# A change to a kernel

A Trainium2 kernel in raw Bass. Each change is traced through the code before it is run; then its result is given, and at the end why.

## The inputs

From the reference program:

~~~python
D_MODEL = 1024
BATCH = 1
SEQ = 1024
DEPTH = 1
CONV_WIDTH = 4
RMS_EPS = 1e-6
LRU_WIDTH = D_MODEL
LRU_HEADS = 16
LRU_HEAD_DIM = LRU_WIDTH // LRU_HEADS
LRU_C = 8.0
SSD_INNER = 2 * D_MODEL
SSD_HEAD_DIM = 64
SSD_HEADS = SSD_INNER // SSD_HEAD_DIM
SSD_GROUPS = 4
SSD_HEADS_PER_GROUP = SSD_HEADS // SSD_GROUPS
SSD_STATE = 128
SSD_CHUNK = 128
SSD_CONV_DIM = SSD_INNER + 2 * SSD_GROUPS * SSD_STATE
PEER_HEADS = 8
PEER_KEYS = 128
PEER_EXPERTS = PEER_KEYS * PEER_KEYS
PEER_TOPK = 16
PEER_QUERY_DIM = 256
PEER_HALF = PEER_QUERY_DIM // 2
PEER_TOKEN_BLOCK = 128
IN_DIM = LRU_WIDTH + SSD_INNER + SSD_CONV_DIM + SSD_HEADS + 2 * D_MODEL
kernel_name = 'hybrid_rglru_ssd_peer_block'
~~~

The reference program's inputs, by name, type and shape:

~~~text
x: float32 [1, 1024, 1024]
c: float32 [1, 1024]
w_ada: float32 [1, 1024, 6144]
b_ada: float32 [1, 6144]
norm_pre_mix: float32 [1, 1024]
norm_post_mix: float32 [1, 1024]
norm_pre_ffn: float32 [1, 1024]
norm_post_ffn: float32 [1, 1024]
w_in: float32 [1, 1024, 8224]
lru_conv_w: float32 [1, 4, 1024]
lru_conv_b: float32 [1, 1024]
lru_wa: float32 [1, 16, 64, 64]
lru_ba: float32 [1, 1024]
lru_wx: float32 [1, 16, 64, 64]
lru_bx: float32 [1, 1024]
lru_lambda: float32 [1, 1024]
ssd_conv_w: float32 [1, 4, 3072]
ssd_conv_b: float32 [1, 3072]
ssd_dt_bias: float32 [1, 32]
ssd_a_log: float32 [1, 32]
ssd_d: float32 [1, 32]
ssd_norm_w: float32 [1, 2048]
w_lru_out: float32 [1, 1024, 1024]
w_ssd_out: float32 [1, 2048, 1024]
w_o: float32 [1, 1024, 1024]
peer_wq: float32 [1, 1024, 2048]
peer_sub_keys: float32 [1, 8, 2, 128, 128]
peer_down: float32 [1, 16384, 1024]
peer_up: float32 [1, 16384, 1024]
~~~

## The kernel

This version passes the check below. Parts that the changes do not touch are left out, as marked.

~~~python
from contextlib import ExitStack
import concourse.bass as bass
from concourse import mybir
F32 = mybir.dt.float32
F32R = mybir.dt.float32r
BF16 = mybir.dt.bfloat16
U32 = mybir.dt.uint32
ALU = mybir.AluOpType
ACT = mybir.ActivationFunctionType
AX = mybir.AxisListType
P = 128
T = 1024
TB = T // P
TH = 512
D = 1024
# ... lines 16 to 29 left out
NA = 3
# ... lines 31 to 44 left out
class Machine:
    def __init__(self, nc, stack):
        self.nc, self.stack = nc, stack
        self.phase_sems = []
    def sb(self, stack, name, shape, dt=F32):
        return stack.enter_context(self.nc.sbuf_tensor(name, shape, dt))
    def ps(self, stack, name, shape, dt=F32):
        return stack.enter_context(self.nc.psum_tensor(name, shape, dt))
    def kept_sem(self, name):
        return self.stack.enter_context(self.nc.semaphore(name))
    def sem(self, name):
        self.phase_sems.append(self.nc.alloc_semaphore(name))
        return self.phase_sems[-1]
# ... lines 58 to 62 left out
def vectors_and_norm(m, inp, keep):
    nc = m.nc
    with ExitStack() as st:
# ... lines 66 to 120 left out
        with nc.Block() as block:
            @block.sync
            def _(sp):
# ... lines 124 to 137 left out
                for n in range(FIRST):
                    piece(n)
                    for t in (2 * n, 2 * n + 1):
                        sp.dma_start(x_in[:, t, :], inp["x"][0, t * P:(t + 1) * P, :]).then_inc(x_loaded[t // 2], 16)
                for g, (seg, norm) in enumerate(((2, "norm_post_mix"), (5, "norm_post_ffn"))):
                    sp.dma_start(gate_rows[:, g, :], inp["b_ada"][0, seg * D:(seg + 1) * D].partition_broadcast(P)
                                 ).then_inc(row_vecs_loaded, 16)
                    sp.dma_start(norm_rows[:, g, :], inp[norm][0].partition_broadcast(P)).then_inc(row_vecs_loaded, 16)
# ... lines 146 to 162 left out
            def _(act):
# ... lines 164 to 170 left out
                act.activation(std[:], ssq[:], ACT.Sqrt, bias=eps[:], scale=1.0 / D).then_inc(std_ready, 1)
                for n in range(TURNS):
                    k, half = divmod(n, 2)
                    act.wait_ge(full_ready, n + 1)
                    act.copy(hT[0][:, k, half * TH:(half + 1) * TH], h_full[:, n % 2, :]).then_inc(hi_ready, 1)
# ... lines 176 to 237 left out
            def _(pe):
# ... lines 239 to 263 left out
                pe.wait_ge(xn_ready, TB)
# ... lines 265 to 278 left out
def wait_from(eng, sem, value):
    if not isinstance(value, int) or value > 0:
        eng.wait_ge(sem, value)
# ... lines 282 to 284 left out
    for sem in sems:
# ... lines 286 to 288 left out
def project_in(m, inp, keep, scratch):
# ... lines 290 to 297 left out
    with ExitStack() as st:
# ... lines 299 to 328 left out
        exp_done, v_done, sqrt_done = m.sem("lru_exp_tanh"), m.sem("lru_v_done"), m.sem("lru_sqrt_done")
# ... lines 330 to 343 left out
        with nc.Block() as block:
            @block.sync
            def _(sp):
                sp.dma_start(dt_raw[:], inp["w_in"][0, :, COL_DT:COL_DT + SH].rearrange("(k p) n -> p k n", p=P)
                             ).then_inc(small_loaded, 16)
                sp.dma_start(dt_bias[:], inp["ssd_dt_bias"][0].partition_broadcast(P)).then_inc(small_loaded, 16)
                def load(col):
                    def body(i, u):
                        wait_from(sp, lo_done, i - 1)
                        sp.dma_start(w_raw[:, u], w_in(col, i)).then_inc(w_loaded[u], 16)
                    return body
# ... lines 355 to 365 left out
            def _(pool):
# ... lines 367 to 373 left out
                def cut(i, u, seg=0):
                    pool.wait_ge(w_loaded[u], of_buffer(i, u) + 16)
                    wait_from(pool, mm_done, i - 1)
                    alone(pool, pool_passed)
                    pool.tensor_copy(w_hi[:, u], w_raw[:, u]).then_inc(hi_done, 1)
                    pool.wait_ge(hi_done, i + 1)
                    pool.tensor_tensor(w_lo[:, u], w_raw[:, u], w_hi[:, u].bitcast(F32), ALU.subtract
                                       ).then_inc(lo_done, 1)
# ... lines 382 to 439 left out
            def _(act):
# ... lines 441 to 443 left out
                act.copy(fin[0:SH, 0, :], ps_g[0:SH].rearrange("p a b -> p (a b)")).then_inc(dt_done, 1)
# ... lines 445 to 450 left out
                def conv(i, u, seg):
                    act.wait_ge(mm_done, i + 1)
                    wait_from(act, conv_step, i * 4 - 4)
                    act.copy(pre[:, u, CW - 1:], ps[u][:].rearrange("p h n -> p (h n)")).then_inc(evac_done, 1)
                    if seg == 1:
# ... lines 456 to 459 left out
                        act.dma_start(scratch["xbc"][bass.ds((i - B_XBC) * P, P), :], fin[:, u]).then_inc(stored[u], 16)
# ... lines 461 to 468 left out
                def lru(j, q):
                    if q < 2:
                        act.wait_ge(lru_mm, j * 2 + q + 2)
                        if q == 0:
                            act.wait_ge(ix_done, j + 1)
                            act.wait_ge(exp_done, j * 2 + 1)
# ... lines 475 to 478 left out
                    if q == 1:
# ... lines 480 to 482 left out
                        act.activation(a_[:], r_[:], ACT.Exp, scale=sp_out[:, bass.ds(j, 1)]).then_inc(exp_done, 1)
                        act.activation(th[:], r_[:], ACT.Tanh, scale=sp_in[:, bass.ds(j, 1)]).then_inc(exp_done, 1)
# ... lines 485 to 487 left out
                    if q == 3:
                        act.wait_ge(scan_done, j + 2)
                        act.dma_start(scratch["y_lru"][bass.ds(j * P, P), :], hl[:]).then_inc(h_stored, 16)
# ... lines 491 to 498 left out
            def _(dve):
# ... lines 500 to 503 left out
                dve.tensor_tensor(sp_in[:, KD:].rearrange("p (t h) -> p t h", h=SH),
                                  ps_dt[:, 0:TB * SH].rearrange("p (t h) -> p t h", h=SH),
                                  dt_bias[:].unsqueeze(1).to_broadcast([P, TB, SH]), ALU.add).then_inc(sp_dve, 1)
# ... lines 507 to 545 left out
                with dve.Fori(0, KD) as j:
                    dve.wait_ge(exp_done, j * 2 + 3)
# ... lines 548 to 556 left out
def ssd(m, inp, keep, scratch):
# ... lines 558 to 564 left out
    with ExitStack() as st:
# ... lines 566 to 594 left out
        ps_s = m.ps(st, "p2_s", [P, 512])
        ps_y = m.ps(st, "p2_y", [P, 512])
        ps_q = m.ps(st, "p2_q", [P, 512])
        loaded = [m.sem(f"chunk_loaded{i}") for i in range(2)]
# ... lines 599 to 609 left out
        def heads(ap):
# ... lines 611 to 616 left out
        with nc.Block() as block:
            @block.sync
            def _(sp):
                sp.dma_start(a_row[:], inp["ssd_a_log"][0].partition_broadcast(P)).then_inc(rows_loaded, 16)
                sp.dma_start(d_row[:], inp["ssd_d"][0].partition_broadcast(P)).then_inc(rows_loaded, 16)
                def load(c, u):
                    wait_from(sp, yg_done, c * 4 - 4)
                    sp.dma_start(xbc[:, u], scratch["xbc"].rearrange("(k p) t -> p k t", p=P)[:, :, bass.ds(c * P, P)]
                                 ).then_inc(loaded[u], 16)
                    sp.dma_start(zc[:, u], scratch["z"].rearrange("(k p) t -> p k t", p=P)[:, :, bass.ds(c * P, P)]
                                 ).then_inc(loaded[u], 16)
# ... lines 628 to 668 left out
            def _(pe):
# ... lines 670 to 677 left out
                def turn(c, u, g):
                    n = c * 4 + g
                    if g == 0:
                        pe.wait_ge(loaded[u], of_buffer(c, u) * 2 + 32)
# ... lines 682 to 706 left out
                def multiply(c, u, g):
# ... lines 708 to 711 left out
                    pe.matmul(ps_s[:], bt[:, v], xdd[:, v], start=True, stop=True).then_inc(state_mm, 1)
# ... lines 713 to 749 left out
            def _(act):
# ... lines 751 to 757 left out
                def step(c, u, g):
# ... lines 759 to 762 left out
                    act.copy(xt[:, v], ps_x[:]).then_inc(xt_done, 1)
# ... lines 764 to 781 left out
                def keep_sum(c, g):
                    act.wait_ge(ss_done, c * 4 + g + 1)
                    alone(act, act_passed)
                    act.copy(token_slice(ss_all, g, 1, c).rearrange("p o t -> p (o t)"), ps_q[:, 0:P]).then_inc(ss_kept, 1)
# ... lines 786 to 790 left out
            def _(dve):
# ... lines 792 to 828 left out
                def add_state(c, u, g):
                    n = c * 4 + g
                    dve.wait_ge(state_mm, n + 1)
                    dve.tensor_tensor(state[:, g], state_dec[:], ps_s[:], ALU.add).then_inc(state_done, 1)
# ... lines 833 to 858 left out
def merge(m, inp, keep, scratch):
# ... lines 860 to 866 left out
    with ExitStack() as st:
# ... lines 868 to 887 left out
        def stages(eng, start, step, early=None):
# ... lines 889 to 900 left out
        with nc.Block() as block:
            @block.sync
            def _(sp):
# ... lines 904 to 910 left out
                def step(q, half, kind, gg, j):
# ... lines 912 to 915 left out
                    w = inp["w_lru_out"][0] if kind == 0 else inp["w_ssd_out"][0, (kind - 1) * D:kind * D, :]
# ... lines 917 to 922 left out
                    sp.dma_start(gates[:, j], scratch["gates"][bass.ds(n * P + min(kind, 1) * D, P),
                                                               half * TH:(half + 1) * TH]).then_inc(g_loaded[j], 16)
                    if q == STAGES - 2:
                        sp.dma_start(w_o[:, bass.ds(n, 1), :].rearrange("p o d -> p (o d)").bitcast(F32),
                                     inp["w_o"][0, bass.ds(n * P, P), :]).then_inc(w_o_loaded, 16)
                for n in range(KD):
                    sp.dma_start(first_raw[:, n], scratch["y_lru"][n * P:(n + 1) * P, 0:TH]).then_inc(first_loaded[n], 16)
# ... lines 930 to 942 left out
            def _(act):
                def high(q, n, j):
                    s = n + q * KD
                    half, kind = divmod(q, KINDS)
                    if isinstance(s, int):
                        act.wait_ge(first_loaded[n], 16)
                    elif kind == 0:
# ... lines 950 to 953 left out
                    src = first_raw[:, n] if isinstance(s, int) else y_raw[:, j]
                    act.copy(y_hi[q % 2][:, bass.ds(n, 1), :].rearrange("p o t -> p (o t)"), src).then_inc(y_hi_done, 1)
                def cut(q, half, kind, gg, j):
                    u, b = j % 2, gg * 4 + (q * KD + j)
                    act.wait_ge(w_loaded[u], (b - u) * 8 + 16)
                    act.wait_ge(mm_done, b + 1)
                    act.copy(w_hi[:, j], w_raw[:, u]).then_inc(hi_done, 1)
# ... lines 961 to 976 left out
                stages(act, start, step, early=cut)
            @block.vector
            def _(dve):
                ahead(dve, y_lo_done, part_done, by=4)
                ahead(dve, add_done)
                def low(q, n, j):
                    s = n + q * KD
                    at = lambda ap: ap[q % 2][:, bass.ds(n, 1), :].rearrange("p o t -> p (o t)")
                    src = first_raw[:, n] if isinstance(s, int) else y_raw[:, j]
# ... lines 986 to 1051 left out
def post_mix(m, inp, keep, scratch):
    nc = m.nc
    ident, mod, gate_rows = keep["ident"], keep["mod"], keep["gate_rows"]
    DH = D // 2
    with ExitStack() as st:
        mg = [m.sb(st, "merged_hi", [P, KD, T], F32R), keep["merged_lo"]]
        wo = [m.sb(st, "w_o_hi", [P, KD, D], F32R), keep["w_o"]]
        x_in = m.sb(st, "x_res", [P, 2, D])
        junk = m.sb(st, "pm_square", [P, D])
        x1 = m.sb(st, "x1_sb", [P, 2, D])
        xn = m.sb(st, "x1_normed", [P, D])
        h2 = m.sb(st, "h2_sb", [P, 2, KD, P])
        stat = m.sb(st, "pm_stat", [P, TB, 2, 3])
# ... lines 1065 to 1074 left out
        def slices():
            for n in range(2 * KD):
                which, k = n % 2, n // 2
                yield n, which, k
        def low(eng, which, k):
            hi, lo = (mg, wo)[which]
            eng.wait_ge(hi_done, 2 * k + which + 1)
            eng.tensor_tensor(lo[:, k, :], lo[:, k, :].bitcast(F32), hi[:, k, :].bitcast(F32), ALU.subtract
                              ).then_inc(lo_done[which], 1)
        with nc.Block() as block:
            @block.sync
            def _(sp):
                def load_x(t):
                    sp.dma_start(x_in[:, t % 2], inp["x"][0, t * P:(t + 1) * P, :]).then_inc(x_loaded[t % 2], 16)
                load_x(0)
                load_x(1)
                for t in range(TB):
                    sp.wait_ge(x1_done, t + 1)
                    sp.dma_start(scratch["x1"][t * P:(t + 1) * P, :], x1[:, t % 2]).then_inc(stored[t % 2], 16)
                    if t + 2 < TB:
                        load_x(t + 2)
                    sp.wait_ge(h2_done, KD * (t + 1))
                    sp.dma_start(scratch["h2"].rearrange("(k p) t -> p k t", p=P)[:, :, t * P:(t + 1) * P],
                                 h2[:, t % 2]).then_inc(h_stored[t % 2], 16)
                for u in range(2):
                    sp.wait_ge(stored[u], 8 * TB)
                    sp.wait_ge(h_stored[u], 8 * TB)
# ... lines 1102 to 1107 left out
            def _(act):
                act.wait_ge(eps_set, 1)
                for n, which, k in slices():
                    hi, lo = (mg, wo)[which]
                    act.copy(hi[:, k, :], lo[:, k, :].bitcast(F32)).then_inc(hi_done, 1)
                for t in range(TB):
                    for which in range(2):
                        s = 2 * t + which
                        if which == 0:
# ... lines 1117 to 1121 left out
                        act.activation(junk[:], src, ACT.Square, accum_out=stat[:, t, which, 0:1]).then_inc(ssq_done, 1)
                        act.wait_ge(ssq_done, s + 1)
                        act.activation(stat[:, t, which, 1:2], stat[:, t, which, 0:1], ACT.Sqrt, bias=eps[:],
                                       scale=1.0 / D).then_inc(std_done, 1)
# ... lines 1126 to 1132 left out
            def _(dve):
                for k in range(KD):
                    low(dve, 0, k)
                for t in range(TB):
                    for which in range(2):
                        dve.wait_ge(std_done, 2 * t + which + 1)
                        dve.reciprocal(stat[:, t, which, 2:3], stat[:, t, which, 1:2]).then_inc(rec_done, 1)
                        dve.wait_ge(rec_done, 2 * t + which + 1)
                        if which == 0:
# ... lines 1142 to 1154 left out
            def _(pe):
# ... lines 1156 to 1162 left out
                for t in range(TB):
                    if t >= 2:
                        pe.wait_ge(part_done, t - 1)
                    for half in range(2):
                        n = 0
                        for k in range(KD):
                            if t == 0 and half == 0:
                                for which in range(2):
                                    pe.wait_ge(lo_done[which], k + 1)
# ... lines 1172 to 1179 left out
                turn(TB - 1)
PH, PK, TOPK = 8, 128, 16
HP = 2 * PH
SEL_STEPS = 24
SCORES_READ = 6
def selection(m, st, tag):
    b = {}
    for name, shape, dt in (("scores", [P, 2, 2, PK], F32), ("scores_rest", [P, 2, PK], F32), ("top", [P, 2, TOPK], F32),
                            ("idx", [P, 2, TOPK], U32), ("idx_f", [P, 2, TOPK], F32),
                            ("cand", [P, TOPK, TOPK], F32), ("cand_rest", [P, TOPK, TOPK], F32),
                            ("cv", [P, 2, TOPK], F32), ("ci", [P, TOPK], U32), ("ij", [P, 2, TOPK], U32),
                            ("ij_f", [P, 2, TOPK], F32), ("neg_max", [P, 2], F32), ("hit", [P, 2, TOPK, TOPK], F32),
                            ("pick", [P, 2, 2, TOPK], F32),
                            ("exp", [P, 2, TOPK], F32), ("exp_sum", [P, 2], F32), ("inv", [P, 2], F32)):
        b[name] = m.sb(st, f"{tag}_{name}", shape, dt)
    return b
def select_keys(dve, b, step, n):
    sc, rest, top, idx = b["scores"][:, n % 2], b["scores_rest"], b["top"], b["idx"]
    def after(k):
        wait_from(dve, step, n * SEL_STEPS + k)
# ... lines 1200 to 1212 left out
    dve.tensor_tensor(b["cand"][:], top[:, 0].unsqueeze(2).to_broadcast([P, TOPK, TOPK]),
                      top[:, 1].unsqueeze(1).to_broadcast([P, TOPK, TOPK]), ALU.add).then_inc(step, 1)
def select_picks(dve, b, step, iota, n, keys):
    idx, cv = b["idx"], b["cv"][:, n % 2]
    def after(k):
        wait_from(dve, step, n * SEL_STEPS + k)
# ... lines 1219 to 1232 left out
    dve.tensor_scalar(b["ij"][:, 1], b["ci"][:], TOPK - 1, None, ALU.bitwise_and).then_inc(step, 1)
# ... lines 1234 to 1236 left out
    dve.tensor_tensor(b["hit"][:], b["ij_f"][:].unsqueeze(3).to_broadcast([P, 2, TOPK, TOPK]),
                      iota[:, 0:TOPK].unsqueeze(1).unsqueeze(1).to_broadcast([P, 2, TOPK, TOPK]), ALU.is_equal
                      ).then_inc(step, 1)
    after(22)
    dve.tensor_tensor(b["hit"][:], b["hit"][:], b["idx_f"][:].unsqueeze(2).to_broadcast([P, 2, TOPK, TOPK]),
# ... lines 1242 to 1244 left out
def select_act(act, b, step, exp_done, n):
    act.wait_ge(step, n * SEL_STEPS + 17)
    u = n % 2
    act.activation(b["exp"][:, u], b["cv"][:, u], ACT.Exp, bias=b["neg_max"][:, u:u + 1], accum_out=b["exp_sum"][:, u:u + 1]
                   ).then_inc(exp_done, 1)
def select_rows(dve, b, step, n, id_f, ids, named):
    dve.wait_ge(step, n * SEL_STEPS + 24)
    dve.scalar_tensor_tensor(id_f, b["pick"][:, n % 2, 0], float(PK), b["pick"][:, n % 2, 1], ALU.mult, ALU.add).then_inc(named[0], 1)
    dve.wait_ge(named[0], named[1])
    dve.tensor_copy(ids, id_f).then_inc(named[0], 1)
def select_weights(dve, b, exp_done, inv_done, n, weight, chosen):
    u = n % 2
    dve.wait_ge(exp_done, n + 1)
    dve.reciprocal(b["inv"][:, u:u + 1], b["exp_sum"][:, u:u + 1]).then_inc(inv_done, 1)
    dve.wait_ge(inv_done, n + 1)
    dve.tensor_scalar(weight, b["exp"][:, u], b["inv"][:, u:u + 1], None, ALU.mult).then_inc(chosen, 1)
def expert_keep(m, stack, keep):
    keep["chosen"] = m.sb(stack, "chosen", [P, 2, 3, P])
# ... lines 1263 to 1268 stand in the diff
    ident, h2, x_tok = keep["ident"], keep["h2T"], keep["x_tok"]
    row_f, row_g, row_ids, chosen, iota = (keep[n] for n in ("row_f", "row_g", "row_ids", "chosen", "iota_row"))
    with ExitStack() as st:
# ... lines 1272 to 1276 left out
        key_hi = m.sb(st, "keys_hi", [P, HP, P], F32R)
        key_lo = m.sb(st, "keys_lo", [P, HP, P], F32R)
        w_raw = m.sb(st, "wq_raw", [P, 2, KD, P])
        w_hi = m.sb(st, "wq_hi", [P, 2, KD, P], F32R)
# ... lines 1281 to 1293 stand in the diff
        keys_loaded, keys_turned, keys_cut = m.sem("keys_loaded"), m.sem("keys_turned"), m.sem("keys_cut")
        w_loaded = [m.sem(f"wq_loaded{i}") for i in range(2)]
        hi_done, lo_done = m.sem("wq_hi_done"), m.sem("wq_lo_done")
        q_mm, q_hi_done, q_lo_done = m.sem("q_mm"), m.sem("q_hi_done"), m.sem("q_lo_done")
        s_mm, s_kept, s_taken = m.sem("score_mm"), m.sem("scores_kept"), m.sem("scores_taken")
        s_stored = [m.sem(f"scores_stored{i}") for i in range(2)]
# ... lines 1300 to 1306 stand in the diff
                def load(n, u):
                    wait_from(sp, lo_done, n - 1)
                    sp.dma_start(w_raw[:, u], inp["peer_wq"][0, :, bass.ds(n * P, P)].rearrange("(k p) n -> p k n", p=P)
                                 ).then_inc(w_loaded[u], 16)
                    if isinstance(n, int) and n == 0:
                        for k in range(KD):
                            sp.dma_start(h_raw[:, k], scratch["h2"][k * P:(k + 1) * P, :]).then_inc(h_loaded[k], 16)
# ... lines 1314 to 1319 stand in the diff
                pool.wait_ge(iota_set, 1)
                pool.tensor_copy(iota[:], iota_i[:]).then_inc(iota_set, 1)
                for n in range(HP):
# ... lines 1323 to 1329 left out
            def _(pe):
# ... lines 1331 to 1347 left out
                def query(n, u):
                    pe.wait_ge(lo_done, n + 1)
                    wait_from(pe, q_lo_done, n - 1)
                    for half in range(2):
                        parts = ((h2a, 0, 0, TA), (h2, 0, TA, TH)) if half == 0 else ((h2, TH - TA, 0, TH),)
                        for k in range(KD):
                            if isinstance(n, int) and n == 0 and half == 0:
# ... lines 1355 to 1358 left out
                                                   start=(k == 0 and j == 0 and i == 0),
                                                   stop=(k == KD - 1 and j == 2), skip_group_check=True)
                    mm.then_inc(q_mm, 1)
# ... lines 1362 to 1368 stand in the diff
                                           k[:, bass.ds(n, 1), :].rearrange("p o k -> p (o k)"),
                                           start=(j == 0 and t % 4 == 0), stop=(j == 2), skip_group_check=True)
                    mm.then_inc(s_mm, 1)
                def tile(n, u):
                    query(n, u)
                    if isinstance(n, int) and n == 0:
                        turn_keys()
                    else:
                        scores(n - 1)
                pairs(pe, 0, HP, tile)
                scores(HP - 1)
            @block.scalar
            def _(act):
                for k in range(KD):
                    act.wait_ge(h_loaded[k], 16)
                    act.copy(h2a[0][:, k, :], h_raw[:, k, 0:TA]).then_inc(h_hi, 1)
                    act.copy(h2[0][:, k, :], h_raw[:, k, TA:]).then_inc(h_hi, 1)
                for r in range(2):
                    act.wait_ge(keys_turned, r + 1)
                    act.copy(key_hi[:, r * 8:r * 8 + 8, :], ps_k[:].rearrange("p a b c -> p (a b) c")).then_inc(keys_cut, 1)
                    act.wait_ge(keys_cut, 2 * r + 2)
                for a in range(NA):
                    act.wait_ge(x_turned, a + 1)
                    turned = ps_q2[:].rearrange("p a b -> p (a b)") if a % 2 else ps_k[:].rearrange("p a b c -> p (a b c)")
                    act.copy(x_tok[:, a], turned).then_inc(x_kept, 1)
                def keep_scores(n):
                    h, u = divmod(n, 2)
# ... lines 1396 to 1413 stand in the diff
                    wait_from(act, s_mm, n)
                    act.copy(q_hi[:], ps_qs[n % 2][:].rearrange("p a b -> p (a b)")).then_inc(q_hi_done, 1)
                cut(0)
                cut(1)
                keep_scores(0)
                for h in range(1, PH):
                    cut(h * 2)
                    keep_scores(h * 2 - 1)
# ... lines 1422 to 1431 stand in the diff
            def _(dve):
                for k in range(KD):
                    dve.wait_ge(h_hi, 2 * k + 2)
# ... lines 1435 to 1448 left out
                def choose(h, which):
                    n = number(h, which)
                    dve.wait_ge(s_taken, h * 2 + 2)
                    select_keys(dve, sel, step, n)
                    at = slice(h * TOPK, (h + 1) * TOPK)
                    if which == 0:
                        select_picks(dve, sel, step, iota, n, sel["pick"][:, n % 2])
                        select_rows(dve, sel, step, n, row_f[:, 0, at], row_ids[:, 0, at], (rows_named, 2 * h + 1))
                        select_weights(dve, sel, exp_done, inv_done, n, row_g[:, 0, at], head_chosen)
                    else:
                        select_picks(dve, sel, step, iota, n, chosen[:, 0, 1:3, at])
                        select_weights(dve, sel, exp_done, inv_done, n, chosen[:, 0, 0, at], head_chosen)
                q_low(0)
                q_low(1)
                for h in range(1, PH):
# ... lines 1464 to 1472 stand in the diff
PIECES = 8
def experts_down(m, inp, keep, scratch):
    nc = m.nc
# ... lines 1476 to 1478 left out
    GRANULES = TD // QB
    IN_TILE = WT // QB
    IN_BLOCK = P // QB
# ... lines 1482 to 1488 stand in the diff
        rows = m.sb(st, "down_rows", [P, RING, D])
        wt = [m.sb(st, "weights_out", [P, E1, WT]),
              keep["y_acc"][:].rearrange("p a (e t) -> p (a e) t", t=WT)]
# ... lines 1492 to 1502 stand in the diff
        u_done = [m.sem(f"u_done{half}") for half in range(2)]
        gelu_done = [m.sem(f"gelu_done{half}") for half in range(2)]
        gu_stored = [m.sem(f"gelu_stored{i}") for i in range(2)]
        step, exp_done, inv_done = m.sem("d_sel_step"), m.sem("d_sel_exp"), m.sem("d_sel_inv")
# ... lines 1507 to 1510 left out
        far_done, first_ready, second_ready = m.sem("first_distance_done"), m.sem("first_ready"), m.sem("second_ready")
        w_mm, w_kept = m.sem("weights_mm"), m.sem("weights_kept")
        w_stored = [m.sem(f"weights_stored{i}") for i in range(2)]
# ... lines 1514 to 1520 stand in the diff
        W_FIRST, W_TILES = 12, 110
        def granules_of(n):
            at = lambda t: max(0, min(GRANULES, GRANULES * (t - W_FIRST) // W_TILES))
# ... lines 1524 to 1541 left out
        with nc.Block() as block:
            @block.sync
            def _(sp):
                def load(n):
                    if n >= 2:
                        sp.wait_ge(turned, n - 1)
                    sp.dma_start(raw[:, n % 2], down[n]).then_inc(loaded[n % 2], 16)
                def load_scores(n):
                    b, h = heads[n]
# ... lines 1551 to 1559 stand in the diff
                            load(n)
                    if s + 1 < HEADS:
                        load_scores(s + 1)
                for r in range(2):
                    sp.wait_ge(gu_stored[r], 16 * (E1 // 2))
                    sp.wait_ge(w_stored[r], 16 * PIECES * len(range(r, TD // WT, 2)))
            @block.gpsimd
# ... lines 1567 to 1573 stand in the diff
                    pool.indirect_dma_start(out=rows[:, c % RING, :], out_offset=None, in_=inp["peer_down"][0],
                                            in_offset=bass.IndirectOffsetOnAxis(ap=row_ids[:, a, k:k + 1], axis=0)
                                            ).then_inc(rows_loaded[c % RING], 16)
            @block.tensor
            def _(pe):
                def turn(n):
                    pe.wait_ge(loaded[n % 2], 16 * (n // 2 + 1))
                    for k in range(KD):
                        mm = pe.transpose(ps_d[n % 2][:, k, :], raw[:, n % 2, k * P:(k + 1) * P], ident[:])
# ... lines 1583 to 1595 left out
                def turn_picks(w):
                    pe.wait_ge(head_chosen, max(i for i, (b, h) in enumerate(heads) if b == NA + w) + 1)
# ... lines 1598 to 1625 left out
            def _(act):
                def cut(n):
                    act.wait_ge(turned, n + 1)
                    if n >= 3:
                        act.wait_ge(u_done[1], n - 2)
                    act.copy(d_hi[:, n % 3], ps_d[n % 2][:]).then_inc(hi_done, 1)
# ... lines 1632 to 1637 left out
                def store(n):
                    for half in range(2):
                        act.wait_ge(gelu_done[half], n + 1)
                    act.dma_start(scratch["gu"][n], gu[:, n % 2]).then_inc(gu_stored[n % 2], 16)
# ... lines 1642 to 1656 left out
                def keep_weights(g):
# ... lines 1658 to 1661 left out
                    act.copy(wt[tile % 2][:, :, at * QB:(at + 1) * QB], ps_w[g % 2][:].rearrange("p t e -> p e t")
                             ).then_inc(w_kept, 1)
                def store_weights(tile, piece):
                    act.wait_ge(w_kept, (tile + 1) * IN_TILE)
                    part = slice(piece * PE1, (piece + 1) * PE1)
                    act.dma_start(scratch["w"][part, :, tile * WT:(tile + 1) * WT].rearrange("e p t -> p e t"),
                                  wt[tile % 2][:, part, :]).then_inc(w_stored[tile % 2], 16)
                cut(0)
                cut(1)
                for n in range(E1):
                    gelu(n, 0)
                    if n + 2 < E1:
                        cut(n + 2)
# ... lines 1675 to 1680 left out
                    for head in ended_in(n):
                        select_act(act, sel, step, exp_done, head)
# ... lines 1683 to 1685 left out
            def _(dve):
# ... lines 1687 to 1697 left out
                def keys_of(n):
                    b, h = heads[n]
                    at = slice(h * TOPK, (h + 1) * TOPK)
                    return sel["pick"][:, n % 2] if b < NA else chosen[:, (b - NA) % 2, 1:3, at]
                def name_rows(n):
                    b, h = heads[n]
                    at = slice(h * TOPK, (h + 1) * TOPK)
                    if b < NA:
                        select_rows(dve, sel, step, n, row_f[:, b, at], row_ids[:, b, at],
                                    (rows_named, 2 * fetched_heads.index((b, h)) + 1))
                def choose(n):
                    b, h = heads[n]
                    at = slice(h * TOPK, (h + 1) * TOPK)
                    select_weights(dve, sel, exp_done, inv_done, n,
                                   row_g[:, b, at] if b < NA else chosen[:, (b - NA) % 2, 0, at], head_chosen)
# ... lines 1713 to 1731 left out
                for n in range(E1):
# ... lines 1733 to 1738 left out
                    for head in ended_in(n - 1):
                        choose(head)
                    for c in todo[len(todo) // 2:]:
                        dot(c)
                    if s < HEADS and not odd:
                        dve.wait_ge(s_loaded[s % 2], 16 * (s // 2 + 1))
                        select_keys(dve, sel, step, s)
                    if s < HEADS and odd:
                        select_picks(dve, sel, step, iota, s, keys_of(s))
# ... lines 1748 to 1750 left out
GT = 4
QUADS = P // 4
def experts_up(m, inp, keep, scratch, out):
# ... lines 1754 to 1757 left out
    GROUPS = E1 // GT
    SLOTS = 2 * ND
    BANKS = SLOTS // 2
    FINISH = (*range(NA - 1), *range(NA, TB - 2), NA - 1, TB - 2, TB - 1)
    SETS = 2 if NA > 2 else 1
    SPREADS = 2 * NA
    with ExitStack() as st:
        up_raw = m.sb(st, "up_raw", [P, 2, D])
        gu = m.sb(st, "gelu_in", [P, 2, TD])
        w = m.sb(st, "weights_in", [P, 2, TD])
        g_hi = m.sb(st, "coef_hi", [P, 2, GT, TD], F32R)
        g_lo = m.sb(st, "coef_lo", [P, 2, GT, TD], F32R)
        up_hi = m.sb(st, "up_hi", [P, 2, GT, D], F32R)
        up_lo = m.sb(st, "up_lo", [P, 2, GT, D], F32R)
        rows = m.sb(st, "up_rows", [P, SETS, 4, D])
# ... lines 1773 to 1779 left out
        stat = m.sb(st, "y_stat", [P, TB, 3])
# ... lines 1781 to 1794 left out
        rows_loaded = [[m.sem(f"up_rows_loaded{i}{j}") for j in range(4)] for i in range(SETS)]
        spread_ready, quad_done, rows_kept = m.sem("row_spread_ready"), m.sem("row_quad_done"), m.sem("row_sums_kept")
        up = inp["peer_up"][0].rearrange("(e p) d -> e p d", p=P)
        with nc.Block() as block:
            @block.sync
            def _(sp):
                for n in range(E1):
# ... lines 1802 to 1807 left out
                    sp.dma_start(gu[:, u], scratch["gu"][n]).then_inc(gu_loaded[u], 16)
                    sp.dma_start(w[:, u], scratch["w"][n]).then_inc(w_loaded[u], 16)
                sp.wait_ge(up_lo_done, E1)
                for i, t in enumerate(FINISH):
                    if i >= 2:
                        sp.wait_ge(summed, i - 1)
                    sp.dma_start(x1[:, i % 2], scratch["x1"][t * P:(t + 1) * P, :]).then_inc(x1_loaded[i % 2], 16)
# ... lines 1815 to 1819 left out
                sp.wait_ge(summed, TB)
                sp.dma_start(out[0, b * P:(b + 1) * P, :], acc[:, b, :]).then_inc(out_stored, 16)
                sp.wait_ge(out_stored, 16 * TB)
            @block.gpsimd
            def _(pool):
                pool.memset(eps[:], EPS).then_inc(eps_set, 1)
                def fetch(n):
                    a, i = divmod(n, QUADS)
                    if n == 0:
                        pool.wait_ge(ids_ready, 1)
                    if n >= SETS:
                        pool.wait_ge(quad_done, n - SETS + 1)
                    for j in range(4):
                        t = j * QUADS + i
                        pool.indirect_dma_start(out=rows[:, n % SETS, j, :], out_offset=None, in_=inp["peer_up"][0],
                                                in_offset=bass.IndirectOffsetOnAxis(ap=ids_t[:, a, t:t + 1], axis=0)
                                                ).then_inc(rows_loaded[n % SETS][j], 16)
                def cut(g, j):
                    n, u = g * GT + j, j % 2
# ... lines 1839 to 1848 stand in the diff
                    fetch(n)
                    cut(g, 1)
                    cut(g, 2)
                    if NA > 2:
                        fetch(n + 1)
                    cut(g, 3)
                    fetch(n + NA - 1)
                for n in range((GROUPS - 1) * NA + SETS, GROUPS * NA):
                    fetch(n)
            @block.scalar
            def _(act):
                act.activation(coef[:], row_u[:], ACT.Gelu).then_inc(row_gelu, 1)
                def keep_rows(a):
                    act.wait_ge(quad_done, QUADS * (a + 1))
                    act.copy(acc[:, a, :], ps_r[:].rearrange("p a b -> p (a b)")).then_inc(rows_kept, 1)
                for g in range(GROUPS):
# ... lines 1865 to 1867 left out
                    for j in range(GT):
                        n, u = g * GT + j, j % 2
                        loads = 16 * (n // 2 + 1)
                        act.wait_ge(up_loaded[u], loads)
                        act.copy(up_hi[:, v, j, :], up_raw[:, u]).then_inc(up_hi_done, 1)
                        act.wait_ge(coef_ready, n + 1)
                        act.copy(g_hi[:, v, j, :], gu[:, u]).then_inc(g_hi_done, 1)
# ... lines 1875 to 1879 left out
                square = gu[:].rearrange("p a t -> p (a t)")[:, 0:D]
                act.wait_ge(g_lo_done, GROUPS * GT)
                for i, t in enumerate(FINISH):
# ... lines 1883 to 1892 left out
                    act.activation(stat[:, t, 1:2], stat[:, t, 0:1], ACT.Sqrt, bias=eps[:], scale=1.0 / D).then_inc(std, 1)
            @block.vector
            def _(dve):
# ... lines 1896 to 1914 left out
                def coefs(g, j):
                    n, v, u = g * GT + j, g % 2, j % 2
# ... lines 1917 to 1931 left out
                for g in range(GROUPS):
                    for j in range(GT):
# ... lines 1934 to 1936 left out
                        for s in range(j * SLOTS // GT, (j + 1) * SLOTS // GT):
# ... lines 1938 to 1951 left out
                for s in range(SLOTS):
                    add(GROUPS - 1, s)
                    while done < TB and FINISH[done] < NA - 1:
                        finish(done)
                        done += 1
                    if s % 2 and s // 2 and done < TB - 3:
                        finish(done)
                        done += 1
                while done < TB:
# ... lines 1961 to 1963 left out
            def _(pe):
# ... lines 1965 to 1972 left out
                def quad(n):
# ... lines 1974 to 1976 left out
                    for j in range(4):
                        pe.wait_ge(rows_loaded[n % SETS][j], 16 * (n // SETS + 1))
                    for half in range(2):
                        for j in range(4):
                            mm = pe.matmul(ps_r[j * 32:(j + 1) * 32, half, :], spread[:, n % SPREADS, j, :],
                                           rows[:, n % SETS, j, half * TH:(half + 1) * TH], start=(n % QUADS == 0),
                                           stop=(n % QUADS == QUADS - 1), skip_group_check=True)
                    mm.then_inc(quad_done, 1)
                def first_group():
                    for base in (0, BANKS):
                        for j in range(GT):
# ... lines 1988 to 1990 left out
                            elif j < NA:
                                quad(j)
                            for s in range(base, base + BANKS):
# ... lines 1994 to 1996 left out
                                for n, (a, b) in enumerate(((g_hi, up_hi), (g_hi, up_lo), (g_lo, up_hi))):
                                    mm = pe.matmul(ps_y[s % BANKS][:], a[:, 0, j, t * P:(t + 1) * P],
                                                   b[:, 0, j, half * TH:(half + 1) * TH],
                                                   start=(j == 0 and n == 0), stop=(j == GT - 1 and n == 2))
                                if j == GT - 1:
                                    mm.then_inc(y_mm, 1)
                first_group()
                for g in range(1, GROUPS):
                    v = g % 2
                    pe.wait_ge(g_lo_done, g * GT + GT)
                    pe.wait_ge(up_lo_done, g * GT + GT)
                    for s in range(SLOTS):
# ... lines 2009 to 2014 left out
                        for j in range(GT):
                            for a, b in ((g_hi, up_hi), (g_hi, up_lo), (g_lo, up_hi)):
                                mm = pe.matmul(ps_y[s % BANKS][:], a[:, v, j, t * P:(t + 1) * P],
                                               b[:, v, j, half * TH:(half + 1) * TH],
                                               start=(n == 0), stop=(n == 3 * GT - 1))
                                n += 1
                        mm.then_inc(y_mm, 1)
def build(nc, inp, out):
    scratch = {}
    for name, shape in (("xbc", [XBC, T]), ("z", [SI, T]), ("gates", [2 * D, T]), ("y_lru", [D, T]), ("y_ssd", [SI, T]),
                        ("x1", [T, D]), ("h2", [D, T]), ("scores", [TB * PH, P, 2, PK]), ("gu", [E1, P, TD]),
                        ("w", [E1, P, TD])):
        scratch[name] = nc.dram_tensor(f"scratch_{name}", shape, F32, kind="Internal").ap()
    with ExitStack() as stack:
        m = Machine(nc, stack)
        keep = {
            "ident": m.sb(stack, "ident", [P, P]),
            "mod": m.sb(stack, "mod", [P, 4, KD]),
            "gate_rows": m.sb(stack, "gate_rows", [P, 2, D]),
            "pool_passed": m.kept_sem("pool_passed"),
            "act_passed": m.kept_sem("act_passed"),
            "dve_passed": m.kept_sem("dve_passed"),
            "consts_ready": m.kept_sem("consts_ready"),
        }
        with ExitStack() as mix:
# ... lines 2040 to 2043 left out
            keep["sp_in"] = m.sb(mix, "softplus_in", [P, KD + TB * SH])
            keep["sp_out"] = m.sb(mix, "softplus_out", [P, KD + TB * SH])
            with ExitStack() as project:
                keep["hT"] = [m.sb(project, "hT_hi", [P, KD, T], F32R), m.sb(project, "hT_lo", [P, KD, T], F32R)]
                vectors_and_norm(m, inp, keep)
                m.end_phase()
                project_in(m, inp, keep, scratch)
                m.end_phase()
            keep["y_squares"] = m.sb(mix, "y_squares", [P, SG, T])
            ssd(m, inp, keep, scratch)
            m.end_phase()
            with ExitStack() as merged:
                keep["merged_lo"] = m.sb(merged, "merged_lo", [P, KD, T], F32R)
                keep["merged"] = keep["merged_lo"][:].bitcast(F32)
                keep["w_o"] = m.sb(merged, "w_o_lo", [P, KD, D], F32R)
                merge(m, inp, keep, scratch)
                m.end_phase()
                post_mix(m, inp, keep, scratch)
                m.end_phase()
        keep["y_acc"] = m.sb(stack, "y_acc", [P, TB, D])
        keep["iota_row"] = m.sb(stack, "iota_row", [P, P])
        keep["row_f"] = m.sb(stack, "row_f", [P, NA, P])
        keep["row_g"] = m.sb(stack, "row_weight", [P, NA, P])
        keep["row_u"] = m.sb(stack, "row_u", [P, NA, P])
        with ExitStack() as picks:
            expert_keep(m, picks, keep)
            queries(m, inp, keep, scratch)
            m.end_phase()
            experts_down(m, inp, keep, scratch)
            m.end_phase()
        experts_up(m, inp, keep, scratch, out)
_INS = ["x", "c", "w_ada", "b_ada", "norm_pre_mix", "norm_post_mix", "norm_pre_ffn", "norm_post_ffn", "w_in",
        "lru_conv_w", "lru_conv_b", "lru_wa", "lru_ba", "lru_wx", "lru_bx", "lru_lambda", "ssd_conv_w", "ssd_conv_b",
        "ssd_dt_bias", "ssd_a_log", "ssd_d", "ssd_norm_w", "w_lru_out", "w_ssd_out", "w_o", "peer_wq",
        "peer_sub_keys", "peer_down", "peer_up"]
_OUTS = [((1, T, D), "float32")]
def kernel(**inputs):
# ... lines 2081 to 2085 left out
    arrays, inp = {}, {}
    for name in _INS:
        a = _np.ascontiguousarray(inputs[name])
        arrays[f"in_{name}_dram"] = a
        inp[name] = nc.dram_tensor(f"in_{name}_dram", a.shape, _mybir.dt.from_np(a.dtype), kind="ExternalInput").ap()
    shape, dtype = _OUTS[0]
    out = nc.dram_tensor("out_0_dram", shape, _mybir.dt.from_np(_np.dtype(dtype)), kind="ExternalOutput").ap()
    build(nc, inp, out)
    r = _run(nc, [arrays], core_ids=[0])
    return r.results[0]["out_0_dram"]
~~~

## The check

Each version is built for the chip and then run in the instruction-level simulator with its race detector on. The run must end, and the outputs must be finite and agree with the reference within bounds. A version can fail by a data race, a semaphore race, a deadlock, NaN or inf, wrong values, a read of memory that it has not written, or a refusal by the build. The simulator fills memory that was never written with NaN and refuses most reads of bytes that still belong to an earlier tile.

## Change 1, to the kernel above

~~~diff
--- before.py
+++ after.py
@@ -1263,6 +1263,9 @@
     keep["h2T"] = [m.sb(stack, "h2T_hi", [P, KD, TD], F32R), m.sb(stack, "h2T_lo", [P, KD, TD], F32R)]
     keep["x_tok"] = m.sb(stack, "x_tok_rows", [P, NA, D])
     keep["row_ids"] = m.sb(stack, "row_ids", [P, NA, P], U32)
+    keep["sel"] = selection(m, stack, "sel")
+    keep["down_raw"] = m.sb(stack, "down_raw", [P, 2, D])
+    keep["down_loaded"] = [m.kept_sem(f"down_loaded{i}") for i in range(2)]
 EARLY = 7
 def queries(m, inp, keep, scratch):
     nc = m.nc
@@ -1281,13 +1284,13 @@
         w_lo = m.sb(st, "wq_lo", [P, 2, KD, P], F32R)
         q_hi = m.sb(st, "q_hi", [P, T], F32R)
         q_lo = m.sb(st, "q_lo", [P, T], F32R)
-        score = m.sb(st, "scores", [P, 2, TB - 1, PK])
+        score = m.sb(st, "scores", [P, 2, TB, PK])
         ps_q = m.ps(st, "p4_q", [P, 2, TH])
         ps_q2 = m.ps(st, "p4_q2", [P, 2, TH])
         ps_s = m.ps(st, "p4_s", [P, TB, PK])
         ps_k = m.ps(st, "p4_k", [P, 2, 4, P])
         ps_qs = (ps_q, ps_q2)
-        sel = selection(m, st, "query_sel")
+        sel = keep["sel"]
         h_loaded = [m.sem(f"h2_loaded{i}") for i in range(KD)]
         h_hi, h_lo = m.sem("h2_hi_done"), m.sem("h2_lo_done")
         x_turned, x_kept = m.sem("x_tok_turned"), m.sem("x_tok_kept")
@@ -1300,7 +1303,7 @@
         step, exp_done, inv_done = m.sem("q_sel_step"), m.sem("q_sel_exp"), m.sem("q_sel_inv")
         rows_named, head_chosen = m.sem("q_rows_named"), m.sem("q_head_chosen")
         def number(h, which):
-            return 2 * h + which if h < EARLY else EARLY + h
+            return 2 * h + which
         with nc.Block() as block:
             @block.sync
             def _(sp):
@@ -1314,6 +1317,9 @@
                         sp.dma_start(keys[:], inp["peer_sub_keys"][0].rearrange("h p k d -> k (h p) d")
                                      ).then_inc(keys_loaded, 16)
                 pairs(sp, 0, HP, load)
+                for n in range(2):
+                    sp.dma_start(keep["down_raw"][:, n], inp["peer_down"][0, n * P:(n + 1) * P, :]
+                                 ).then_inc(keep["down_loaded"][n], 16)
             @block.gpsimd
             def _(pool):
                 pool.iota(iota_i[:], pattern=[[1, P]], base=0, channel_multiplier=0).then_inc(iota_set, 1)
@@ -1362,7 +1368,7 @@
                 def scores(n):
                     pe.wait_ge(q_lo_done, n + 1)
                     wait_from(pe, s_kept, n)
-                    wait_from(pe, s_taken, n)
+                    wait_from(pe, s_taken, min(n, 2 * EARLY) if isinstance(n, int) else n)
                     for t in range(TB):
                         for j, (q, k) in enumerate(((q_hi, key_hi), (q_hi, key_lo), (q_lo, key_hi))):
                             mm = pe.matmul(ps_s[:, t, :], q[:, t * P:(t + 1) * P],
@@ -1396,18 +1402,16 @@
                     act.wait_ge(s_mm, n + 1)
                     if n >= 2:
                         act.wait_ge(s_stored[u], 16 * (n // 2))
-                    act.copy(score[:, u], ps_s[:, 1:, :]).then_inc(s_kept, 1)
+                    act.copy(score[:, u], ps_s[:]).then_inc(s_kept, 1)
                     if h >= 1:
                         act.wait_ge(step, number(h - 1, 0) * SEL_STEPS + SCORES_READ)
                     if h >= 1 and h < EARLY:
                         act.wait_ge(step, number(h - 1, 1) * SEL_STEPS + SCORES_READ)
                     if h < EARLY:
                         act.copy(sel["scores"][:, number(h, 1) % 2, u], ps_s[:, NA, :])
-                    elif number(h, 0) >= 2:
-                        act.wait_ge(step, (number(h, 0) - 2) * SEL_STEPS + SCORES_READ)
-                    act.copy(sel["scores"][:, number(h, 0) % 2, u], ps_s[:, 0, :]).then_inc(s_taken, 1)
+                        act.copy(sel["scores"][:, number(h, 0) % 2, u], ps_s[:, 0, :]).then_inc(s_taken, 1)
                     act.wait_ge(s_kept, n + 1)
-                    act.dma_start(scratch["scores"].rearrange("(b h) t p k -> t b h p k", h=PH)[:, 1:, h:h + 1, u, :]
+                    act.dma_start(scratch["scores"].rearrange("(b h) t p k -> t b h p k", h=PH)[:, :, h:h + 1, u, :]
                                   .rearrange("t b o k -> t (b o) k"), score[:, u]).then_inc(s_stored[u], 16)
                 def cut(n):
                     act.wait_ge(q_mm, n + 1)
@@ -1422,10 +1426,8 @@
                     cut(h * 2 + 1)
                     select_act(act, sel, step, exp_done, number(h - 1, 0))
                     keep_scores(h * 2)
-                    if h - 1 < EARLY:
-                        select_act(act, sel, step, exp_done, number(h - 1, 1))
+                    select_act(act, sel, step, exp_done, number(h - 1, 1))
                 keep_scores(HP - 1)
-                select_act(act, sel, step, exp_done, number(PH - 1, 0))
                 for u in range(2):
                     act.wait_ge(s_stored[u], 8 * HP)
             @block.vector
@@ -1464,9 +1466,7 @@
                     q_low(h * 2)
                     choose(h - 1, 0)
                     q_low(h * 2 + 1)
-                    if h - 1 < EARLY:
-                        choose(h - 1, 1)
-                choose(PH - 1, 0)
+                    choose(h - 1, 1)
 RING = 4
 QB = 4
 WT = 64
@@ -1482,7 +1482,7 @@
     PE1 = E1 // PIECES
     junk = keep["gate_rows"][:, 0, :]
     with ExitStack() as st:
-        raw = m.sb(st, "down_raw", [P, 2, D])
+        raw = keep["down_raw"]
         d_hi = m.sb(st, "downT_hi", [P, 3, KD, P], F32R)
         d_lo = m.sb(st, "downT_lo", [P, 3, KD, P], F32R)
         gu = m.sb(st, "gelu_out", [P, 2, TD])
@@ -1492,11 +1492,11 @@
         picks = m.sb(st, "picks_turned_sb", [P, 2, 4, P])
         a_ = m.sb(st, "first_weighted", [P, 2, QB, P])
         b_ = m.sb(st, "hit_second", [P, 2, QB, P])
-        sel = selection(m, st, "down_sel")
+        sel = keep["sel"]
         ps_d = [m.ps(st, f"p5_down{i}", [P, KD, P]) for i in range(2)]
         ps_u = [m.ps(st, f"p5_u{half}", [P, TH]) for half in range(2)]
         ps_w = [m.ps(st, f"p5_w{i}", [P, QB, P]) for i in range(2)]
-        loaded = [m.sem(f"down_loaded{i}") for i in range(2)]
+        loaded = keep["down_loaded"]
         s_loaded = [m.sem(f"scores_loaded{i}") for i in range(2)]
         turned = m.sem("down_turned")
         hi_done, lo_done = m.sem("down_hi_done"), m.sem("down_lo_done")
@@ -1514,7 +1514,7 @@
         down = inp["peer_down"][0].rearrange("(e p) d -> e p d", p=P)
         def block_heads(b):
             return [(b, h) for h in range(PH)]
-        heads = [(NA, h) for h in range(EARLY, PH)] + block_heads(NA + 1) + block_heads(1) + [
+        heads = [(b, h) for h in range(EARLY, PH) for b in (NA, 0)] + block_heads(NA + 1) + block_heads(1) + [
             x for b in range(NA + 2, TB) for x in block_heads(b)] + [x for a in range(2, NA) for x in block_heads(a)]
         fetched_heads = [x for x in heads if x[0] < NA]
         HEADS = len(heads)
@@ -1551,9 +1551,7 @@
                     if n >= 2:
                         sp.wait_ge(step, (n - 2) * SEL_STEPS + SCORES_READ)
                     sp.dma_start(sel["scores"][:, n % 2], scratch["scores"][b * PH + h]).then_inc(s_loaded[n % 2], 16)
-                load(0)
                 load_scores(0)
-                load(1)
                 for s in range(STEPS):
                     for n in (2 * s + 2, 2 * s + 3):
                         if n < E1:
@@ -1567,7 +1565,7 @@
             def _(pool):
                 for c in range(TA):
                     a, k = divmod(c, P)
-                    if a and k % TOPK == 0:
+                    if k % TOPK == 0 and (a, k // TOPK) in fetched_heads:
                         pool.wait_ge(rows_named, 2 * fetched_heads.index((a, k // TOPK)) + 2)
                     if c >= RING:
                         pool.wait_ge(dot_done, c - RING + 1)
@@ -1839,10 +1837,13 @@
                     pool.wait_ge(up_hi_done, n + 1)
                     pool.tensor_tensor(up_lo[:, g % 2, j, :], up_raw[:, u], up_hi[:, g % 2, j, :].bitcast(F32),
                                        ALU.subtract).then_inc(up_lo_done, 1)
-                for n in range(SETS):
+                cut(0, 0)
+                cut(0, 1)
+                fetch(0)
+                cut(0, 2)
+                cut(0, 3)
+                for n in range(1, SETS):
                     fetch(n)
-                for j in range(GT):
-                    cut(0, j)
                 for g in range(1, GROUPS):
                     n = (g - 1) * NA + SETS
                     cut(g, 0)
~~~

### Trace

1. The hunks in order.
- `expert_keep` gains the `selection` buffers, `down_raw` [P,2,D] and two kept semaphores, `down_loaded`.
- In `queries`, `score` grows from 7 to 8 blocks, `sel` becomes the kept one, and `number` becomes `2*h+which`.
- SP in `queries` gains two loads of `peer_down` into `down_raw`.
- PE `scores` caps its `s_taken` wait at 14.
- ACT `keep_scores` stores all 8 blocks. The block 0 copy and the `s_taken` increment happen only for h < 7. `select_act` for head 7 goes.
- DVE drops `choose(7, 0)`.
- `experts_down` takes `raw`, `sel` and `loaded` from `keep`. `heads` now begins (3,7), (0,7). SP drops `load(0)` and `load(1)`. Pool's `rows_named` wait now tests membership in `fetched_heads`.
- `experts_up` moves Pool's `fetch(0)` behind two cuts and `fetch(1)` behind four.

2. Space. `down_raw` adds 2·1024·4 = 8192 B and `score` adds 2·128·4 = 1024 B during `queries`. `sel` was already there, and `experts_down` held both already. Printed and evident residents in `queries`: ident 512, mod 128, gate_rows 8192, y_acc 32768, iota 512, row_f/g/u 4608, chosen 3072, h2T 40960 (TD = 640 inferred), x_tok 12288, row_ids 1536, sel 8408, down_raw 8192, together 121176 B. Local: keys_hi/lo 16384, wq 24576, q 8192, score 8192, giving 178520 B. `h_raw`, `h2a`, `keys` and `iota_i` are declared in lines left out, and some may alias `y_acc`. The usable space is about 208 KiB, so about 34,300 B remain for them. The total cannot be formed, so space remains a risk without a finding.

3. `s_taken`. Could capping it lose a guard or starve a wait? Increments now come from n = 0..13, 14 in all. PE at n = 0 waits for nothing. At n = 7 it waits for 7. At n = 14, reached as `scores(n - 1)` with n = 15, the value is 14 even if n is a register, and it is met. At n = 15 the call is `scores(HP - 1)`, an int, so `min(15, 14)` gives 14. The guard on `ps_s` at n = 15 is `s_kept` ≥ 15. The copy that raises it, `act.copy(score[:, u], ps_s[:])`, is the only reader of `ps_s` for h = 7. DVE waits `s_taken >= h*2+2`, at most 14 for h = 6. This closes.

4. The order between ACT and DVE at the end of `queries`. For h = 7, ACT runs `cut(14)`, `keep_scores(13)`, `cut(15)`, `select_act(12)`, `keep_scores(14)`, `select_act(13)`, `keep_scores(15)`. `keep_scores(14)` waits for step ≥ 12·24+6 = 294. DVE reaches it in `choose(6,0)` after `s_taken` 14, raised by `keep_scores(13)`, earlier on ACT. `select_act(13)` waits for 13·24+17 = 329, from `choose(6,1)`, which is behind `q_low(15)`. `cut(15)` precedes it on ACT. `select_weights` for 13 waits for `exp_done` 14, and `select_act` calls number 0..13, so 14 increments. No cycle appears. For h < 7, `number` gives what it gave before, and the removed `elif` served head 7 only.

5. The score store. `score[:, u]` is [P,8,128]. The destination `[:, :, h:h+1, u, :]` becomes t × 8 × 128. The shapes agree. ACT reads 1024 fp32 of `ps_s` where it read 896, in the same two banks, after `s_mm >= n+1`. The final waits `8 * HP` = 128 per slot equal 8 stores of 16. Row b·8+h for (0,7) is 7, which both u = 0 and u = 1 now write before the phase ends.

6. The early `down_raw` load. `inp["peer_down"][0, n*P:(n+1)*P, :]` equals `down[n]` for an (e p) split. Each kept semaphore gets 16. In the next phase, PE's `turn(0)` and `turn(1)` wait for 16. SP's first loads there are 2 and 3, as `2*s+2, 2*s+3` begins at 2. `load(2)` waits for `turned >= 1` and raises `down_loaded[0]` to 32, the value `turn(2)` asks for. The load need not land before the phase ends, since no printed writer touches those bytes and `turn` waits. Could `end_phase` clear the two? Its body is left out; `sem` appends to `phase_sems`, while `kept_sem` does not, as with `act_passed`.

7. The kept `sel` in `experts_down`. `load_scores(0)` and `load_scores(1)` overwrite both score slots at once. Their former readers ran on DVE in the previous block. DVE's own chain passed through `after` waits and `select_weights`. The new `step` semaphore starts at 0 with n = 0, so its counts stay in line.

8. Head naming. `fetched_heads` is (0,7), the 8 of block 1, the 8 of block 2. Pool at a = 0, k = 112 waits for 2·0+2 = 2. `name_rows` on n = 1 uses `named[1]` = 1 and makes two increments. Block 1 head 0 has index 1, waits for 4 at Pool and names 3 on DVE. Columns k < 112 of a = 0 were named in `queries`. `keys_of(1)` returns `sel["pick"][:, 1]`, which `select_rows` reads at `n % 2`; the parity matches. `row_g[:, 0, 112:128]` is written by `choose`.

9. The schedule. HEADS rises from 49 to 50, and every head after the first comes one step, two tiles, later. Picks end near tile 99, below 128. Block 7 is complete at index 41, about tile 83. If TD/QB = 160 granules spread from tile 12 over 110 tiles, its picks are needed near tile 100. Block 4 ends near tile 19 and is needed near 34. Could a dot on DVE stand before the head that names its row? Row 112 is named near tile 3. Block 1 starts at s = 10, about tile 21, while row 128 at an even three dots a tile falls near tile 42. Block 2 starts at s = 42, with picks after the dots of tile 85, while row 256 at that rate would also fall in tile 85. Previously the picks came at tile 83. The lines that form `todo` are left out, so this possible cycle can be neither shown nor closed; it remains the chief doubt.

10. `experts_up`. `cut(0,1)` needs `up_hi_done` 2. ACT gives it after `coef_ready` 1 and its `g_hi` copy; no printed wait there needs a quad. `cut(0,2)` needs raw buffer 0 refilled, and `cut(0,0)` has freed it. PE's `quad(0)` waits for rows from `fetch(0)`, and the cuts before it do not depend on PE in any printed line. `fetch(2)` still follows `cut(1,0)` and waits for `quad_done` 1. The set of fetches is unchanged: 0, 1, then from 2. Rows 0 and 1 go to different sets.

11. Weighing. No printed line gives a certain fault. The riskiest new access is PE's read of `down_raw` across the phase boundary, closed by `pe.wait_ge(loaded[n % 2], 16 * (n // 2 + 1))`. The open risks are the unseen dot schedule at row 256, a hang if it is an even three a tile, and the space left in `queries`. The forecast is a pass with that reserve.

Verdict before the run: it passes the check (chance of passing: 70 in 100).

### Result

The version passed the check. It also gave the right result on a Trainium2 chip.

## Why change 1 passed

A near version deadlocked:

~~~text
DeadlockException: Deadlock detected!
simulate(): machine quiescent with 40 timeline(s) still parked — deadlock:
  core 0 I-10180: parked on SemWait { wait: SyncWait { sync_type: semaphore, id: 131, ant_name: Some("scores_taken"), wait_mode: sem_ge_imm, wait_value: Some(15), wait_reg: None }, receive_overhead_ns: 29 }
  core 0 I-
~~~

From that version to this one:

~~~diff
--- before.py
+++ after.py
@@ -1369,5 +1369,5 @@
                     pe.wait_ge(q_lo_done, n + 1)
                     wait_from(pe, s_kept, n)
-                    wait_from(pe, s_taken, n)
+                    wait_from(pe, s_taken, min(n, 2 * EARLY) if isinstance(n, int) else n)
                     for t in range(TB):
                         for j, (q, k) in enumerate(((q_hi, key_hi), (q_hi, key_lo), (q_lo, key_hi))):
~~~

The easiest place to break was PE's last score product. After the change `.then_inc(s_taken, 1)` stands inside `if h < EARLY:`, so only n = 0 to 13 raise it: 14 increments. `scores(HP - 1)` is called with n = 15. The near version's `wait_from(pe, s_taken, n)` asks for 15, and its message names that wait: `scores_taken`, `sem_ge_imm`, `wait_value: Some(15)`. That product never starts, so `s_mm` never reaches the 16 that `keep_scores(HP - 1)` wants on ACT. The other parked instructions are cut off in the message; ACT is likely among them.

`min(n, 2 * EARLY)` turns the 15 into 14, which n = 13 supplies. The reuse of `ps_s` stays guarded. For head 7 its only reader is `act.copy(score[:, u], ps_s[:]).then_inc(s_kept, 1)`, and PE at n = 15 still waits for `s_kept` 15. For earlier heads `s_taken` covers the two further copies, up to 14. DVE asks for `h*2 + 2`, at most 14 for head 6.

The rule, from code and message: the increments that a monotone semaphore receives must add up to at least what its highest wait asks.

The trace in hindsight. The forecast was right, and step 3 decided it: 14 increments, highest wait 14, `s_kept` guarding the last reuse.

Step 7 is false where it says "overwrite both score slots at once": `load_scores(1)` follows `load(2)` and `load(3)` on SP, hence `turned` ≥ 2. Its conclusion is unaffected.

Step 2 rested on buffers whose declarations are left out and an inferred TD, step 6 partly on the unseen `end_phase`, step 9 on the unseen `todo` and an assumed even rate. The pass settles that space suffices, that the kept semaphores serve as needed, and that the suspected hang at row 256 does not occur. It does not show the real dot schedule.

To carry over. When an increment moves under a condition, recount the total it can reach and compare it with every remaining wait, the final call outside the loop included. Then check that another semaphore still covers each buffer reader for the skipped trips.
